# A change to a kernel

A Trainium2 kernel in Tile for eight cores. Each change is traced through the code before it is run; then its result is given, and at the end why.

## The inputs

From the reference program:

~~~python
D_MODEL = 1024
BATCH = 1
SEQ = 512
DEPTH = 2
HEAD_DIM = 64
N_HEADS_A = D_MODEL // HEAD_DIM // 2
N_GROUPS_B = D_MODEL // HEAD_DIM // 2
WIDTH_A = N_HEADS_A * HEAD_DIM
WIDTH_B = N_GROUPS_B * HEAD_DIM
MIX_WIDTH = WIDTH_A + WIDTH_B
MIX_IN_WIDTH = 3 * WIDTH_A + 2 * WIDTH_B
DILATED_PATTERNS = ((128, 1), (512, 4), (2048, 16))
SGU_CHUNK = 128
RWKV_HEADS = D_MODEL // HEAD_DIM
D_DECAY_LORA = 64
D_AAA_LORA = 64
D_MV_LORA = 32
D_GATE_LORA = 160
RWKV_GN_EPS = 64e-5
N_EXPERTS = 16
N_EXPERT_GROUPS = 4
EXPERTS_PER_GROUP = N_EXPERTS // N_EXPERT_GROUPS
TOP_K = 2
D_EXPERT = 256
N_EVEN = (DEPTH + 1) // 2
N_ODD = DEPTH // 2
RMS_EPS = 1e-6
kernel_name = 'hybrid_dilated_sgu_rwkv7_grouped_moe'
~~~

## The kernel

This version passes the check below. Parts that the changes do not touch are left out, as marked.

~~~python
import contextlib
from concourse import mybir
import concourse.bass as bass
BF = mybir.dt.bfloat16
F16 = mybir.dt.float16
F32 = mybir.dt.float32
I32 = mybir.dt.int32
ACT = mybir.ActivationFunctionType
ALU = mybir.AluOpType
AX = mybir.AxisListType
GROUPS = [list(range(8))]
ALL = ("core_a", "core_b", "hbm")
def input_shard_spec():
    return {
        "ada_w": (None, None, None, ALL),
        "ada_b": (None, None, ALL),
        "sgu_norm_g": (None, ALL),
        "sgu_w": (None, ALL, None, None),
        "sgu_b": (None, ALL, None),
        "rwkv_w_rkv": (None, None, None, ALL),
        "rwkv_w0": (None, ALL),
        "rwkv_w2": (None, None, ALL),
# ... lines 23 to 34 left out
def kernel(tc, ins, outs):
    nc = tc.nc
    out = outs[0]
    pids = {"v": nc.vector.partition_id(), "s": nc.sync.partition_id()}
    order = tc.manual_schedule()
    with order, tc.sbuf_pool(name="sb", bufs=1) as sb, tc.psum_pool(name="ps", bufs=7) as pp, tc.psum_pool(name="pw", bufs=1) as pw:
        Kernel(tc, nc, ins, out, sb, pp, pw, pids).run()
class Kernel:
    def __init__(self, tc, nc, ins, out, sb, pp, pw, pid):
        self.tc, self.nc, self.ins, self.out, self.sb, self.pp, self.pid = tc, nc, ins, out, sb, pp, pid
        self.cur = sb
        self.pw = pw
        self.mod = {}
        self.moew = {}
        self.adaw = {}
    def T(self, name, shape, dt=F16, tag=None):
        return self.cur.tile(shape, dt, name=name, tag=tag or name)
    def TP(self, name, shape, dt=F16, tag=None):
        return self.sb.tile(shape, dt, name=name, tag=tag or name)
    @contextlib.contextmanager
    def scope(self, name):
        with self.tc.sbuf_pool(name=name, bufs=1, reuse_waits="tile") as pool:
            self.cur = pool
            yield
        self.cur = self.sb
    def PS(self, name, shape, dt=F32):
        return self.pp.tile(shape, dt, name=name, tag="ps")
    def coll(self, dst, src, **kw):
        tc = self.tc
        with tc.collective(replica_groups=GROUPS, shared_outs=[dst], sems=1) as cc:
            n = cc.remote_dma_broadcast_einops(dst, src, remote_sem=cc.sems[0], **kw)
            cc.wait_inc(cc.sems[0], n, acquire=[dst])
    def load(self, dst, src, after=None):
        d = self.nc.sync.dma_start(out=dst, in_=src)
        if after is not None:
            info = mybir.DependencyInfo(mybir.DependencyClass.Sync, mybir.DependencyReason.DATA)
            self.tc.add_manual_dep(d.ins, after.ins.name, info, reason="prefetch behind an exchange")
        return d
    def warm(self, n, on=None, width=512):
        w = self.pw.tile([128, 512], F32, name="warm", tag="warm")
        for i in range(n):
            src = self.zero16[:, :width]
            if on is not None and i == 0:
                src = on
            self.nc.tensor.matmul(w[:, : src.shape[-1]], self.id16[:], src, start=True, stop=True)
    def consts0(self):
        nc, T = self.nc, self.T
# ... lines 82 to 84 left out
        D = T("dist", [128, 128], F32)
# ... lines 86 to 106 left out
    def consts(self):
        nc, T = self.nc, self.T
# ... lines 109 to 125 left out
        CS = T("CS", [128, 4, 128], F16)
# ... lines 127 to 136 left out
        T, D, le, g = self.T, self.D, self.le, self.nc.gpsimd
# ... lines 138 to 157 left out
        self.SUI = self.TP("SUI", [128, 2, 128], F32)
# ... lines 159 to 161 left out
        self.SUP = self.TP("SUP", [128, 64], F32)
# ... lines 163 to 169 left out
    def attention_bias(self):
        T, v, CS = self.T, self.nc.vector, self.CS
        self.BT = T("BT", [128, 512], F16)
        self.BS = T("BS", [128, 512], F16)
        v.tensor_scalar(self.BT[:], self.CT[:].rearrange("p a b -> p (a b)"), 0.0, -30000.0, ALU.is_equal, ALU.mult)
        v.tensor_scalar(self.BS[:], CS[:].rearrange("p a b -> p (a b)"), 0.0, -30000.0, ALU.is_equal, ALU.mult)
    def load_ada(self, l, s, after=None):
        t = self.TP("adaw%d%d" % (l, s), [128, 8, 384], BF, tag="adaw%d" % s)
        self.load(t[:], self.ins["ada_w"][l, s].rearrange("(p k) n -> p k n", k=8), after)
        self.adaw[l, s] = t
    def load_moe13(self, l, e, after=None):
        ins = self.ins
        if e == 0:
            self.moew[l] = [self.TP("w%d_%d" % (i, l), sh, BF, tag="mw%d" % i) for i, sh in ((1, [128, 2, 8, 256]), (3, [128, 2, 8, 256]), (2, [128, 2, 2, 1024]))]
        w1, w3, w2 = self.moew[l]
        self.load(w1[:, e], ins["moe_w1"][l, e].rearrange("(k p) n -> p k n", p=128), after)
        self.load(w3[:, e], ins["moe_w3"][l, e].rearrange("(k p) n -> p k n", p=128), after)
    def load_moe2(self, l, after=None):
        for e in range(2):
            self.load(self.moew[l][2][:, e], self.ins["moe_w2"][l, e].rearrange("(m p) c -> p m c", p=128), after)
    def loads0(self):
        T, ins, load = self.T, self.ins, self.load
        self.c_b = self.TP("c_b", [128, 8], BF)
        load(self.c_b[:], ins["c"][0].rearrange("(p k) -> p k", k=8))
        self.load_ada(0, 0)
        self.adab = T("adab", [12, 128], BF)
        load(self.adab[:], ins["ada_b"].rearrange("l s (j p) -> (l s j) p", p=128))
        self.xt = T("xt", [128, 4, 1024], BF)
        for b in range(4):
            load(self.xt[:, b, :], ins["x"][0, b * 128 : (b + 1) * 128, :])
    def load_win(self, after):
        self.win = self.T("win", [128, 8, 5, 64], BF)
        for i, seg in enumerate((0, 3, 1, 2, 4)):
            self.load(self.win[:, :, i, :], self.ins["mix_w_in"][0, :, bass.ds(self.pid["s"] * 64 + 512 * seg, 64)].rearrange("(k p) c -> p k c", p=128), after)
    def loads01(self, after):
        T, ins = self.T, self.ins
        def load(d, s_):
            self.load(d, s_, after)
# ... lines 208 to 224 left out
    def loads02(self, after):
        ins = self.ins
        def load(d, s_):
            self.load(d, s_, after)
        self.load_moe13(0, 1, after)
        vec = self.vec
        load(vec[0:48, :], ins["rwkv_mu"][0].rearrange("i (k p) -> (i k) p", p=128))
        load(vec[48:56, :], ins["final_norm_g"].rearrange("(k p) -> k p", p=128))
        for i, n in enumerate(["rwkv_w0", "rwkv_a0", "rwkv_k_k", "rwkv_k_a", "rwkv_ln_w", "rwkv_ln_b"]):
            load(vec[68 + i : 69 + i, :], ins[n][0:1])
        load(vec[74:75, :], ins["rwkv_r_k"].rearrange("a h n -> a (h n)"))
    def load_wout(self, i, after):
        wo = self.ins["mix_w_out"][0, 512 * i : 512 * i + 512].rearrange("(r p) c -> p r c", p=64)
        self.load(self.wout[64 * i : 64 * i + 64], wo, after)
    def load_wrkv(self, i, after):
        if i == 0:
            self.wrkv = self.TP("wrkv", [128, 3, 8, 128], BF)
        self.load(self.wrkv[:, i], self.ins["rwkv_w_rkv"][0, i].rearrange("(k p) n -> p k n", p=128), after)
# ... lines 243 to 255 left out
    def load_wo(self, after):
        self.wo = self.TP("wo", [128, 8, 1024], BF, tag="wproj")
        self.load(self.wo[:], self.ins["rwkv_w_o"][0].rearrange("(k p) c -> p k c", p=128), after)
    def ada_cols(self, sets, name, extra=0):
        nc, T = self.nc, self.T
        n = len(sets)
        ps = self.PS("ps_ada" + name, [128, 3 * n])
        for i, ls in enumerate(sets):
            for j in range(3):
                for k in range(8):
                    nc.tensor.matmul(ps[:, 3 * i + j : 3 * i + j + 1], self.adaw[ls][:, k, j * 128 : (j + 1) * 128],
                                     self.ca[:, k : k + 1], start=k == 0, stop=k == 7)
        mine = self.TP("ada_m" + name, [128, 3 * n + extra], F32)
        i0 = 2 * sets[0][0] + sets[0][1]
        self.ada_mine = nc.vector.tensor_tensor(mine[:, 0 : 3 * n], ps[:], self.adabT[:, 3 * i0 : 3 * (i0 + n)], ALU.add)
        return mine
    def ada_gather(self, mine, name):
        n = mine.shape[-1]
        every = self.TP("ada_e" + name, [128, 8, n], F32)
        self.coll(every[:], mine[:], repeat="R p f -> S p R f")
        return every
    def ada_part(self, sets, name):
        return self.ada_gather(self.ada_cols(sets, name), name)
    def ada_take(self, sets, every):
        nc = self.nc
        for i, ls in enumerate(sets):
            m = self.TP("mod%d%d" % ls, [128, 24], F32)
            nc.vector.tensor_copy(m[:].rearrange("p (r j) -> p r j", j=3), every[:, :, 3 * i : 3 * i + 3])
            nc.vector.tensor_scalar(m[:, 8:16], m[:, 8:16], 1.0, None, ALU.add)
            self.mod[ls] = m
    def squares(self, cs, ts, ps_ms, first, last):
        nc = self.nc
        nc.scalar.activation(self.sq[:, cs, ts], self.X[:, cs, ts], ACT.Square)
        for k in range(cs.start, cs.stop):
            nc.tensor.matmul(ps_ms, self.avg_b[:], self.sq[:, k, ts], start=first and k == cs.start, stop=last and k == cs.stop - 1)
    def rsqrt(self, out, in_, eps, scale=1.0, tmp=None):
        a = self.nc.scalar
        tmp = out if tmp is None else tmp
        a.activation(tmp, in_, ACT.Ln, bias=eps, scale=scale)
        a.activation(out, tmp, ACT.Exp, scale=-0.5)
    def table(self):
        self.nc.scalar.preload_act_table_set("natural_log_exp_and_others")
    def sigmoid(self, out, in_, tmp):
        nc = self.nc
        nc.scalar.activation(tmp, in_, ACT.Exp, scale=-1.0)
        nc.vector.tensor_scalar(tmp, tmp, 1.0, None, ALU.add)
        nc.vector.reciprocal(out, tmp)
    def shift16(self, ls):
        s = self.TP("shift%d%d" % ls, [128, 8], F16)
        self.nc.vector.tensor_copy(s[:], self.mod[ls][:, 0:8])
        return s
    def mixer0(self):
        nc, T, PS = self.nc, self.T, self.PS
        pe, v, a, g = nc.tensor, nc.vector, nc.scalar, nc.gpsimd
        W = self.win
        h0 = self.h0
        ps_qu = PS("ps_qu", [128, 512])
        ps_k = PS("ps_k", [64, 512])
# ... lines 314 to 318 left out
        def vz(t):
            for k in range(8):
                pe.matmul(ps_vz[:, t], h0[:, k, t * 128 : (t + 1) * 128], W[:, k, 3:5, :], start=k == 0, stop=k == 7)
# ... lines 322 to 362 left out
        P = []
# ... lines 364 to 381 left out
        ev = self.ada_gather(mine, "b")
# ... lines 383 to 412 left out
        sh = self.sh0 = self.shift16((0, 1))
        self.router_scale((0, 1))
        self.router_shift((0, 1))
        self.bias = [self.biases(sh, 0, 0)]
        self.warm(2)
        self.project(o_all, self.wout, (0, 0), (0, 1), sh, lambda i: None, 0)
    def router_scale(self, nxt):
        self.rws = self.TP("rws", [128, 8, 16], F32)
        self.nc.vector.tensor_tensor(self.rws[:], self.rw32[:], self.mod[nxt][:, 8:16].unsqueeze(2).to_broadcast([128, 8, 16]), ALU.mult)
    def router_shift(self, nxt):
        pe, v = self.nc.tensor, self.nc.vector
        m = self.mod[nxt]
        ps = self.PS("ps_rc", [64, 16])
        for k in range(8):
            pe.matmul(ps[:], m[:, k : k + 1].to_broadcast([128, 64]), self.rw32[:, k, :], start=k == 0, stop=k == 7)
        self.rc = self.TP("rt_c", [64, 16], F32)
        v.tensor_copy(self.rc[:], ps[:])
        return self.rc
    def project(self, o_all, w, ls, nxt, sh, then, l):
        nc, T, PS = self.nc, self.T, self.PS
        pe, v, a, g = nc.tensor, nc.vector, nc.scalar, nc.gpsimd
        m = self.mod[ls]
        scale = self.mod[nxt][:, 8:16]
# ... lines 436 to 469 left out
        H = self.TP("Hm", [128, 8, 8, 64], F16)
# ... lines 471 to 489 left out
        if l == 0:
# ... lines 491 to 493 left out
            v.tensor_scalar(self.oneka[:], self.vecT[:, 71:72], -1.0, 1.0, ALU.mult, ALU.add)
    def biases(self, sh, l, e):
        pe, v = self.nc.tensor, self.nc.vector
        w1, w3, _ = self.moew[l]
        ps = self.PS("ps_bias", [128, 4])
        for j in range(2):
            for i, w in enumerate((w1, w3)):
                for k in range(8):
                    pe.matmul(ps[:, 2 * j + i : 2 * j + i + 1], w[:, e, k, j * 128 : (j + 1) * 128], sh[:, k : k + 1], start=k == 0, stop=k == 7)
        b = self.TP("bias%d" % e, [128, 4], F32)
        v.tensor_copy(b[:], ps[:])
        return b
    def route(self, s, s2):
        nc, T, PS = self.nc, self.T, self.PS
        pe, v, a, g = nc.tensor, nc.vector, nc.scalar, nc.gpsimd
        a.activation(s2, s2, ACT.Tanh, scale=0.5)
# ... lines 510 to 536 left out
    def moe(self, l, sh):
        nc, T, PS = self.nc, self.T, self.PS
        pe, v, a, g = nc.tensor, nc.vector, nc.scalar, nc.gpsimd
        H = self.H
        w1, w3, w2 = self.moew[l]
        hid = []
        G = T("Gm", [128, 2, 8, 64], F16)
        def gates():
            gb = T("rt_gb", [128, 16, 64], F16)
            for i in range(2):
                ps = PS("ps_g", [128, 8, 64])
                for e in range(8):
                    pe.matmul(ps[:, e, :], self.gt[:, 8 * i + e : 8 * i + e + 1].to_broadcast([64, 128]), self.id16[0:64, 0:64], start=True, stop=True)
                a.activation(gb[:, 8 * i : 8 * i + 8, :], ps[:], ACT.Copy)
            self.coll(G[:], gb[:], rearrange="R p (S e) t -> S p e R t")
# ... lines 552 to 598 left out
            def mm(c, i):
                pe.matmul(pss[c][:], w2[:, i // 2, i % 2, c * 128 : (c + 1) * 128], hid[i][:, :, ts], start=i == 0, stop=i == 3)
# ... lines 601 to 621 left out
        def new(nm, part):
            return T(nm, [128, 8, 8, part[1] - part[0]], F16, tag="%s%d%d" % (nm, l, part[0]))
        def total(part):
            ts, n = slice(*part), part[1] - part[0]
            ps = PS("ps_sum", [128, 8, n])
            for r in range(8):
                pe.matmul(ps[:], self.id16[:], recvs[part][:, r], start=r == 0, stop=r == 7)
            v.tensor_tensor(self.X[:, :, ts], self.X[:, :, ts], ps[:], ALU.add)
# ... lines 630 to 645 left out
    def middle(self, parts, sends, recvs, w2_part, total, scaled, evs):
        T, PS = self.T, self.PS
        pe, v, a = self.nc.tensor, self.nc.vector, self.nc.scalar
        A, B, C = self.parts = parts
# ... lines 650 to 652 left out
        self.Hh = {p: self.Hs[p][:, :, (p[1] - p[0] if p == A else 0) :].rearrange("p k (r t) -> p k r t", t=p[1] - p[0]) for p in parts}
        def squares(p):
            ts = slice(*p)
            a.activation(self.sq[:, :, ts], self.X[:, :, ts], ACT.Square)
        def mean(p):
            pms[p] = PS("ps_ms", [128, p[1] - p[0]])
            for k in range(8):
                pe.matmul(pms[p][:], self.avg_b[:], self.sq[:, k, slice(*p)], start=k == 0, stop=k == 7)
        def norm(p):
            n = p[1] - p[0]
            rs = T("rb", [128, n], F16, tag="rb0%d" % p[0])
            rf = T("rbf", [128, n], F32, tag="rbf%d" % p[0])
            self.rsqrt(rs[:], pms[p][:], self.eps[:, 0:1], tmp=rf[:])
            v.tensor_tensor(self.h1[:, :, slice(*p)], xas[p][:], rs[:].unsqueeze(1).to_broadcast([128, 8, n]), ALU.mult)
# ... lines 667 to 669 left out
            def exchange(p):
                sem, dst = cc.sems[parts.index(p)], recvs[p][:]
                n = cc.remote_dma_broadcast_einops(dst, sends[p][:], remote_sem=sem, rearrange="R p S c t -> S p R c t")
                cc.wait_inc(sem, n, acquire=[dst])
            def gather(p):
                sem, dst = cc.sems[3 + parts.index(p)], self.Hh[p]
                n = cc.remote_dma_broadcast_einops(dst, self.h1[:, :, slice(*p)], remote_sem=sem, repeat="R p k t -> S p k R t")
                cc.wait_inc(sem, n, acquire=[dst])
# ... lines 678 to 708 left out
    def shifted(self, v, lo, hi):
        sh = self.sh1
        if hi == 64:
            self.hfull = self.TP("hfull", [128, 8, 64])
            self.hs = self.TP("hs", [128, 8, 64])
        h, hs = self.hfull, self.hs
        v.tensor_tensor(h[:, :, lo:hi], self.h1[:, :, lo:hi], sh[:].unsqueeze(2).to_broadcast([128, 8, hi - lo]), ALU.add)
        e = min(hi + 1, 64)
        v.tensor_tensor(hs[:, :, lo + 1 : e], h[:, :, lo : e - 1], h[:, :, lo + 1 : e], ALU.subtract)
    def tail(self, parts, sends, recvs, w2_part, total, scaled, evs):
        nc, T, PS = self.nc, self.T, self.PS
# ... lines 720 to 725 left out
        for n, o in own.items():
            v.tensor_reduce(o[:], self.id16[0 : 4 * n, 0 : 4 * n].rearrange("p (a t) -> p t a", t=n), AX.X, ALU.add)
        def squares(p):
            ts = slice(*p)
            a.activation(self.sq[:, :, ts], self.X[:, :, ts], ACT.Square)
        psf, pms, rss = {}, {}, {}
        def turn(p):
            n, ts = size[p], slice(*p)
            psf[p] = PS("ps_fin", [4 * n, 2, 128], F16)
            for j in range(2):
                pe.transpose(psf[p][:, j, :], xas[p][:, j], self.id16[:])
            pms[p] = PS("ps_ms", [4 * n, n])
            for k in range(8):
                pe.matmul(pms[p][:], self.avg_b[:, 0 : 4 * n], self.sq[:, k, ts], start=k == 0, stop=k == 7)
        def pick(p):
            n = size[p]
            rss[p] = T("rb", [4 * n, 1], F32, tag="rb%d" % p[0])
            junk = T("rj", [4 * n, n], F32, tag="rj%d" % p[0])
            v.scalar_tensor_tensor(junk[:], pms[p][:], 1.0, own[n][:], ALU.mult, ALU.mult, accum_out=rss[p][:])
            self.rsqrt(rss[p][:], rss[p][:], self.eps[0 : 4 * n, 0:1])
        def final(p):
            fo = T("fo", [4 * size[p], 2, 128], BF, tag="fo%d" % p[0])
            v.tensor_scalar(fo[:], psf[p][:], rss[p][:], None, ALU.mult)
            return fo
        outs = [recvs[p][:] for p in parts] + [falls[p][:] for p in parts]
        with self.tc.collective(replica_groups=GROUPS, shared_outs=outs, sems=6) as cc:
            def exchange(p):
                sem, dst = cc.sems[parts.index(p)], recvs[p][:]
                n = cc.remote_dma_broadcast_einops(dst, sends[p][:], remote_sem=sem, rearrange="R p S c t -> S p R c t")
                cc.wait_inc(sem, n, acquire=[dst])
            def gather(p, fo):
                sem, dst = cc.sems[3 + parts.index(p)], falls[p][:]
                n = cc.remote_dma_broadcast_einops(dst, fo[:].rearrange("p j c -> p (j c)"), remote_sem=sem, repeat="R p f -> S p R f")
                cc.wait_inc(sem, n, acquire=[dst])
                n = size[p]
                for q in range(4):
                    (nc.sync, nc.scalar)[q % 2 if p == parts[2] else 0].dma_start(out=out[q, p[0] : p[1]], in_=falls[p][n * q : n * q + n])
            A, B, C = parts
# ... lines 764 to 796 left out
        pr = (self.TP("w%dn" % q, [128, 8, 128]), self.TP("w%dm" % q, [128, 8, 128]))
# ... lines 798 to 801 left out
    def lora_weights(self):
        self.lorm = self.TP("lorm", [128, 8, 288])
        for i, lo, hi in ((1, 0, 64), (4, 64, 128), (5, 128, 288)):
            mu = self.vecT[:, 8 * i : 8 * i + 8].unsqueeze(2).to_broadcast([128, 8, hi - lo])
            self.nc.gpsimd.tensor_tensor(self.lorm[:, :, lo:hi], self.lora1[:, :, lo:hi], mu, ALU.mult)
    def mixer1_bias(self):
        PS, pe, v, sh = self.PS, self.nc.tensor, self.nc.vector, self.sh1
        ps_b = PS("ps_b3", [128, 4])
        for q in range(3):
            for k in range(8):
                pe.matmul(ps_b[:, q : q + 1], self.wrkv[:, q, k, :], sh[:, k : k + 1], start=k == 0, stop=k == 7)
        self.b3 = b3 = self.TP("b3", [128, 4], F32)
        v.tensor_copy(b3[:, 0:3], ps_b[:, 0:3])
        v.tensor_tensor(b3[:, 3:4], b3[:, 1:2], self.vecT[:, 70:71], ALU.mult)
    def mixer1_start(self):
        PS, pe = self.PS, self.nc.tensor
        self.p3 = [PS(n, [128, 8, 64]) for n in ("ps_r1", "ps_k1")] + [self.pw.tile([128, 8, 64], F32, name="ps_v1", tag="warm")]
        for p in self.p3:
            pe.matmul(p[:].rearrange("p r t -> p (r t)"), self.id16[:], self.zero16[:], start=True, stop=False, skip_group_check=True)
    def mixer1(self):
        nc, T, PS, vec = self.nc, self.T, self.PS, self.vecT
        pe, v, a, g = nc.tensor, nc.vector, nc.scalar, nc.gpsimd
        W0, A0, KK, KA, LW, LB, RK = (vec[:, 68 + i : 69 + i] for i in range(7))
        Hs, m10, b3 = self.Hs, self.mod[1, 0], self.b3
        parts, Hh = self.parts, self.Hh
        A, B, C = parts
        pr_, pk, pv = self.p3
        Wr, Wk, Wv = self.W
        before = Hs[A][:, :, A[1] - A[0] - 1 : 8 * (A[1] - A[0]) : A[1] - A[0]]
        v.tensor_scalar(before[:, :, 0:1], self.sh1[:].unsqueeze(2), -1.0, None, ALU.mult)
        def proj(p, W, part, mid=None, which=(0, 1)):
            lo, hi = part
            if 0 in which:
                for k in range(8):
                    pe.matmul(p[:, :, lo:hi], W[0][:, k], Hh[part][:, k], start=False, stop=False, skip_group_check=True)
            if 1 not in which:
                return
            if mid:
                mid()
            e = min(hi + 1, 64)
            for k in range(8):
                pe.matmul(p[:, :, lo + 1 : e], W[1][:, k], Hh[part][:, k, :, 0 : e - lo - 1], start=False, stop=part == C and k == 7, skip_group_check=True)
            if part == A:
                for k in range(8):
                    pe.matmul(p[:, :, 0:1], W[1][:, k], before[:, k].unsqueeze(2), start=False, stop=False, skip_group_check=True)
        h, hs = self.hfull, self.hs
        self.shifted(v, *C)
        hpm = T("hprevm", [128, 8, 8], F32)
        hp = T("hprev", [128, 8], F32)
        v.tensor_tensor(hpm[:], before, self.mine8[:].unsqueeze(1).to_broadcast([128, 8, 8]), ALU.mult)
        v.tensor_reduce(hp[:], hpm[:], AX.X, ALU.add)
        v.tensor_tensor(hp[:], hp[:], m10[:, 0:8], ALU.add)
        v.tensor_tensor(hs[:, :, 0:1], hp[:].unsqueeze(2), h[:, :, 0:1], ALU.subtract)
        proj(pk, Wk, A, which=(0,))
        ps = PS("ps_l", [128, 3, 64])
        groups = [(0, 64, 0), (64, 128, 64), (128, 256, 0), (256, 288, 0)]
        pe.matmul(ps[:].rearrange("p i t -> p (i t)"), self.id16[:], self.zero16[:, 0:192], start=True, stop=False, skip_group_check=True)
        for L, x_ in ((self.lora1, h), (self.lorm, hs)):
            for i, (lo, hi, p0) in enumerate(groups):
                for k in range(8):
                    pe.matmul(ps[p0 : p0 + hi - lo, max(0, i - 1), :], L[:, k, lo:hi], x_[:, k, :], start=False, stop=k == 7 and x_ is hs, skip_group_check=True)
        hid = T("lhid", [128, 3, 64])
        g.memset(hid[:, 2, :], 0.0)
        E1 = T("E1", [128, 8, 66])
        g.memset(E1[:, :, 1:2], 1.0)
        a.preload_act_table_set("sigmoid_and_others")
        a.activation(hid[0:64, 0, :], ps[0:64, 0, :], ACT.Tanh)
        a.activation(hid[:, 1, :], ps[:, 1, :], ACT.Sigmoid)
        a.activation(hid[0:32, 2, :], ps[0:32, 2, :], ACT.Sigmoid)
        v.tensor_copy(hid[64:128, 0, :], ps[64:128, 0, :])
        hid_all = T("lhid_all", [128, 8, 3, 64])
        self.coll(hid_all[:], hid[:], repeat="R p i t -> S p R i t")
        proj(pk, Wk, A, which=(1,))
        proj(pk, Wk, B)
        proj(pk, Wk, C, which=(0,))
        ps_k = pk[:].rearrange("p r t -> p (r t)")
        ps_w = PS("ps_w", [128, 512])
        i0 = pe.matmul(ps_w[:], self.wa2[0:64], hid_all[0:64, :, 0, :], start=True, stop=True)
# ... lines 880 to 882 left out
        pe.matmul(ps_a[:], self.wa2[64:128], hid_all[64:128, :, 0, :], start=True, stop=True)
        proj(pk, Wk, C, which=(1,))
        sw = T("sw", [128, 512], F32)
        a.activation(sw[:], ps_w[:], ACT.Sigmoid, bias=W0)
        kk = T("kk", [128, 512])
        a.activation(kk[:], ps_k, ACT.Identity, scale=KK, bias=b3[:, 3:4])
        at = T("at", [128, 512])
        a.activation(at[:], ps_a[:], ACT.Sigmoid, bias=A0)
        self.table()
        c = T("cum", [128, 512], F32)
        v.tensor_tensor_scan(c[:], self.reset[:].rearrange("p a b -> p (a b)"), sw[:], 0.0, ALU.mult, ALU.add)
        c3 = c[:].rearrange("p (a b) -> p a b", b=64)
        sq = T("kk2", [128, 512], BF)
        v.tensor_tensor(sq[:], kk[:], kk[:], ALU.mult)
        ps_n = PS("ps_n", [128, 512])
        proj(pr_, Wr, A)
        proj(pr_, Wr, B, lambda: pe.matmul(ps_n[:], self.bdb16[:], sq[:], start=True, stop=True))
        proj(pr_, Wr, C)
        proj(pv, Wv, A)
        chat = T("chat", [128, 8, 64], F32)
        g.tensor_tensor(chat[:], c3[:, :, 63:64].to_broadcast([128, 8, 64]), c3, ALU.subtract)
        KD = 0.6065306597126334
        E2 = T("E2", [128, 512], BF)
        E4 = T("E4", [128, 512])
        rn = T("rn", [128, 512], F32)
        a.activation(rn[:], ps_n[:], ACT.Ln, bias=self.eps[:, 3:4], scale=float(2.0**20))
        a.activation(rn[:], rn[:], ACT.Exp, bias=self.eps[:, 2:3], scale=-0.5)
        a.activation(E1[:, :, 2:66], c3, ACT.Exp, scale=-KD)
        a.activation(E2[:], c[:], ACT.Exp, scale=KD)
        k2 = T("k2", [128, 512])
        v.tensor_scalar(k2[:], at[:], KA, self.oneka[:], ALU.mult, ALU.add)
        v.scalar_tensor_tensor(kk[:], rn[:], 1e12, kk[:], ALU.min, ALU.mult)
        AR = T("AR", [128, 4, 2, 128])
        Eb = E1[:].rearrange("p (a c) t -> p a c t", c=2)
        split = "p (a c t) -> p a c t"
        Bt = T("Bt", [128, 512], BF)
        bb = T("bb", [128, 512])
        v.tensor_tensor(bb[:], kk[:], at[:], ALU.mult)
        v.tensor_tensor(AR[:, :, 0].rearrange("p a (c t) -> p a c t", c=2), kk[:].rearrange(split, c=2, t=64), Eb[:, :, :, 1:65], ALU.mult)
        v.tensor_tensor(Bt[:], bb[:], E2[:], ALU.mult)
        a.activation(E4[:], chat[:].rearrange("p a b -> p (a b)"), ACT.Exp, scale=-KD)
        rT = T("rT", [128, 512])
        a.activation(rT[:], pr_[:].rearrange("p r t -> p (r t)"), ACT.Identity, bias=b3[:, 0:1])
        Dc = T("Dc", [128, 8], F32)
        a.activation(Dc[:], c3[:, :, 63], ACT.Exp, scale=-KD)
        Kt = T("Kt", [128, 512], BF)
        Bh = T("Bh", [128, 512])
        Kh = T("Kh", [128, 512])
        vT = T("vT", [128, 512])
        def tokmajor(nm, src):
            p = PS("ps_t" + nm, [128, 4, 128], F16)
            for t in range(4):
                pe.transpose(p[:, t, :], AR[:, t, 0, :] if src is None else src[:, t * 128 : (t + 1) * 128], self.id16[:])
            return p
        Btok, Ktok, Vtok = (T(x + "tok", [128, 4, 128]) for x in "BKV")
        U0, W0t = (T(x, [128, 4, 2, 64]) for x in ("U0", "W0"))
        CP = [slice(64 * cc, 64 * cc + 64) for cc in range(2)]
        PR, MR = ([T("P%s%d" % (n, h_), [128, 4, 128]) for h_ in range(2)] for n in ("R", "M"))
        MA, PT, Pm = ([T("%s%d" % (n, h_), [128, 4, 64]) for h_ in range(2)] for n in ("MA", "PT", "Pm"))
        Sn = [T("S0", [128, 4, 64], tag="Sn%d0" % h_) for h_ in range(2)]
        def pair(dst, L, i, h_):
            hp = CP[h_]
            p = PS("ps_pair", [128, 4, 128])
            for tb in range(4):
                pe.matmul(p[:, tb], L[hp, tb * 128 : (tb + 1) * 128], AR[hp, tb, i], start=True, stop=True)
            v.tensor_tensor(dst[h_][:], p[:], self.SUI[:, i, :].unsqueeze(1).to_broadcast([128, 4, 128]), ALU.mult)
        def pair_a(dst, L, h_, mask):
            hp = CP[h_]
            p = PS("ps_pa", [128, 4, 64])
            for tb in range(4):
                for cc in range(2):
                    t0 = tb * 128 + cc * 64
                    pe.matmul(p[CP[cc], tb], L[hp, t0 : t0 + 64], AR[hp, tb, 0, CP[cc]], start=True, stop=True)
            v.tensor_tensor(dst[h_][:], p[:], mask.unsqueeze(1).to_broadcast([128, 4, 64]), ALU.mult)
        def normal(h_):
            p = PS("ps_L", [128, 4, 64], F16)
            for tb in range(4):
                for cp in CP:
                    pe.transpose(p[cp, tb, :], PT[h_][cp, tb, :], self.id16[cp, cp])
            a.activation(Pm[h_][:], p[:], ACT.Copy)
        def product(p, x, y):
            for tb in range(4):
                for cp in CP:
                    pe.matmul(p[cp, tb, :], x[cp, tb, :], y[cp, tb, :], start=True, stop=True)
        def start_sum(h_):
            g.tensor_tensor(Sn[h_][:], PT[h_][:], self.idp[:].unsqueeze(1).to_broadcast([128, 4, 64]), ALU.add)
        def square(h_, lev):
            pm, pt = Pm[h_], PT[h_]
            npt = npm = None
            p3 = PS("ps_pm", [128, 4, 64])
            product(p3, pt, pm)
            npm = T("Pmn", [128, 4, 64], tag="Pmn%d%d" % (h_, lev % 3))
            if h_:
                v.tensor_copy(npm[:], p3[:])
            else:
                a.activation(npm[:], p3[:], ACT.Copy)
            if lev < 4:
                p2 = PS("ps_pt", [128, 4, 64])
                product(p2, pm, pt)
                npt = T("PTn", [128, 4, 64], tag="PTn%d%d" % (h_, lev % 3))
                a.activation(npt[:], p2[:], ACT.Copy)
            Pm[h_], PT[h_] = npm, npt
        def grow(h_, lev):
            p = PS("ps_S", [128, 4, 64])
            product(p, Pm[h_], Sn[h_])
            n = T("Sn", [128, 4, 64], tag="Sn%d%d" % (h_, lev % 2))
            v.tensor_tensor(n[:], p[:], Sn[h_][:], ALU.add)
            Sn[h_] = n
        def wstart():
            p = PS("ps_mv", [128, 4, 2, 64])
            for h_ in range(2):
                for tb in range(4):
                    for cp in CP:
                        pe.matmul(p[cp, tb, h_, :], MA[h_][cp, tb, :], Vtok[cp, tb, CP[h_]], start=True, stop=True)
            a.activation(W0t[:], p[:], ACT.Copy)
        pair_a(PT, Bt, 0, self.SUP[:])
        pair_a(PT, Bt, 1, self.SUP[:])
        proj(pv, Wv, B, which=(0,))
        normal(0)
        normal(1)
        start_sum(0)
        start_sum(1)
        v.scalar_tensor_tensor(k2[:], ps_k, b3[:, 1:2], k2[:], ALU.add, ALU.mult)
        GT = [T("GT%d" % cc, [128, 4, 128]) for cc in range(2)]
        g.memset(GT[0][:], 0.0)
        g.tensor_tensor(Bh[:], bb[:], E4[:], ALU.mult)
        proj(pv, Wv, B, which=(1,))
        square(0, 0)
        square(1, 0)
        v.tensor_tensor(Kt[:], k2[:], E2[:], ALU.mult)
        v.tensor_tensor(AR[:, :, 1].rearrange("p a (c t) -> p a c t", c=2), rT[:].rearrange(split, c=2, t=64), Eb[:, :, :, 2:66], ALU.mult)
        mine = self.ada_cols([(1, 1)], "d")
        i0 = self.ada_mine
        self.load_wo(i0)
        self.load_moe13(1, 1, i0)
        self.load_moe2(1, i0)
        ev = self.ada_gather(mine, "d")
        g.tensor_tensor(Kh[:], k2[:], E4[:], ALU.mult)
        pr = T("pr", [128, 512])
        bdrk = T("bdrk", [128, 128])
        g.tensor_tensor(pr[:], rT[:], k2[:], ALU.mult)
        g.tensor_scalar(bdrk[:], self.bd16[:], RK, None, ALU.mult)
        bv = T("bv", [128, 512])
        for lev in range(1, 6):
            for h_ in range(2):
                grow(h_, lev)
                if lev < 5:
                    square(h_, lev)
            if lev == 1:
                proj(pv, Wv, C)
                a.activation(vT[:], pv[:].rearrange("p r t -> p (r t)"), ACT.Identity, bias=b3[:, 2:3])
            if lev == 2:
                pair_a(MA, Kt, 0, self.SUP[:])
                pair_a(MA, Kt, 1, self.SUP[:])
                p = PS("ps_tV", [128, 4, 128])
                for tb in range(4):
                    pe.matmul(p[:, tb, :], vT[:, tb * 128 : (tb + 1) * 128], self.cen16[:], start=True, stop=True)
                a.activation(Vtok[:], p[:], ACT.Copy)
            if lev == 3:
                a.activation(U0[:].rearrange("p t h n -> p t (h n)"), tokmajor("A", None)[:], ACT.Copy, scale=-1.0)
                pair(PR, Bt, 1, 0)
            if lev == 4:
                wstart()
                a.activation(Btok[:], tokmajor("B", Bh)[:], ACT.Copy)
                pair(PR, Bt, 1, 1)
        a.activation(Ktok[:], tokmajor("K", Kh)[:], ACT.Copy)
        U2, W2 = ([T("%s%d" % (n, q), [128, 2, 2, 64]) for q in range(2)] for n in ("Uf", "Wf"))
        def solve(p, src, q):
            for t in range(2):
                for h_ in range(2):
                    for cp in CP:
                        pe.matmul(p[cp, t, h_, :], Sn[h_][cp, 2 * q + t, :], src[cp, 2 * q + t, h_, :], start=True, stop=True)
        for q in range(2):
            p = PS("ps_u", [128, 2, 2, 64])
            solve(p, U0, q)
            v.tensor_copy(U2[q][:], p[:])
            p = PS("ps_uw", [128, 2, 2, 64])
            solve(p, W0t, q)
            a.activation(W2[q][:], p[:], ACT.Copy)
        Hc = [[T("Hc%d%d" % (q, cc), [128, 2, 64]) for cc in range(2)] for q in range(2)]
        bdb = self.bd[:].unsqueeze(1).to_broadcast([128, 2, 128])
        def trans(cc, q):
            p = PS("ps_gt", [128, 2, 128])
            for t in range(2):
                pe.matmul(p[:, t], U2[q][CP[cc], t].rearrange("p h n -> p (h n)"), Btok[CP[cc], 2 * q + t, :], start=True, stop=True)
            ts = slice(2 * q, 2 * q + 2)
            if cc:
                v.tensor_tensor(GT[1][:, ts], p[:], bdb, ALU.mult)
            else:
                for hp in CP:
                    a.activation(GT[0][hp, ts, hp], p[hp, :, hp], ACT.Copy)
        def inject(cc, q):
            p = PS("ps_hc", [128, 2, 64])
            cp = CP[cc]
            for h_ in range(2):
                hp = CP[h_]
                for t in range(2):
                    tb = 2 * q + t
                    pe.matmul(p[hp, t, :], Btok[cp, tb, hp], W2[q][cp, t, h_, :], start=True, stop=False)
                    pe.matmul(p[hp, t, :], Ktok[cp, tb, hp], Vtok[cp, tb, hp], start=False, stop=True)
            a.activation(Hc[q][cc][:], p[:], ACT.Copy)
        trans(1, 0)
        inject(0, 0)
        inject(1, 0)
        trans(0, 0)
        trans(1, 1)
        inject(0, 1)
        inject(1, 1)
        trans(0, 1)
        gT, g2T, bf = (T(n, [128, 512]) for n in ("gT", "g2T", "bvf"))
        Q = T("Q", [128, 4, 128])
        def read(q):
            p = PS("ps_q1", [128, 2, 128])
            for h_ in range(2):
                for t in range(2):
                    pe.matmul(p[CP[h_], t, :], U2[q][:, t, h_, :], PR[h_][:, 2 * q + t, :], start=True, stop=True)
            ts = slice(2 * q, 2 * q + 2)
            v.tensor_tensor(Q[:, ts], p[:], AR[:, ts, 1, :], ALU.add)
        def gate():
            ps_g = PS("ps_g1", [128, 512])
            pe.matmul(ps_g[:], self.g2[:, 0], hid_all[:, :, 1, :], start=True, stop=False)
            pe.matmul(ps_g[:], self.g2[0:32, 1], hid_all[0:32, :, 2, :], start=False, stop=True)
            a.activation(gT[:], ps_g[:], ACT.Copy)
            a.activation(g2T[:], ps_g[:], ACT.Copy, scale=LW)
        def bonus():
            ps_b = PS("ps_b", [128, 512])
            pe.matmul(ps_b[:], bdrk[:], pr[:], start=True, stop=True)
            a.activation(bf[:], ps_b[:], ACT.Copy)
            g.tensor_tensor(bv[:], bf[:], vT[:], ALU.mult)
        yt = []
        def start(q):
            ps_y = PS("ps_yw", [128, 2, 128])
            yt.append(ps_y)
            pe.matmul(ps_y[:].rearrange("p a b -> p (a b)"), self.id16[:], self.zero16[:, 0:256], start=True, stop=False, skip_group_check=True)
        def within(tb):
            for h_ in range(2):
                pe.matmul(yt[tb // 2][CP[h_], tb % 2], Vtok[:, tb, CP[h_]], MR[h_][:, tb, :], start=False, stop=False, skip_group_check=True)
        oT = T("oT1", [128, 8, 64])
        o2 = oT[:].rearrange("p s t -> p (s t)")
        def inner(tb):
            q, t = tb // 2, tb % 2
            for h_ in range(2):
                hp = CP[h_]
                pe.matmul(yt[q][hp, t], W2[q][:, t, h_, :], PR[h_][:, tb, :], start=False, stop=False, skip_group_check=True)
        def squares(lo, hi):
            y = yt[lo // 256][:].rearrange("p a b -> p (a b)")[:, lo % 256 : lo % 256 + hi - lo]
            y2 = T("y2", [128, hi - lo], BF, tag="y2%d" % lo)
            a.activation(y2[:], y, ACT.Square)
            yg = T("yg", [128, hi - lo], tag="yg%d" % lo)
            v.tensor_tensor(yg[:], y, g2T[:, lo:hi], ALU.mult)
            return lo, hi, yg, y2
        def variance(lo, hi, yg, y2):
            ps_v2 = PS("ps_var", [128, hi - lo])
            pe.matmul(ps_v2[:], self.bda16[:], y2[:], start=True, stop=True)
            rf = T("rv", [128, hi - lo], F32, tag="rv%d" % lo)
            rv = T("rv16", [128, hi - lo], tag="rv16%d" % lo)
            self.rsqrt(rv[:], ps_v2[:], self.eps[:, 1:2], tmp=rf[:])
            return yg, rv
        def finish(parts):
            for lo, hi, yg, rv in parts:
                v.tensor_tensor(yg[:], yg[:], rv[:], ALU.mult)
            for lo, hi, yg, rv in parts:
                v.tensor_tensor(o2[:, lo:hi], yg[:], bv[:, lo:hi], ALU.add)
        st = {1: Hc[0][0][:, 0, :]}
        def outer(ch):
            tb, cc = ch // 2, ch % 2
            for hp in CP:
                pe.matmul(yt[ch // 4][hp, tb % 2, CP[cc]], st[ch][hp], Q[hp, tb, CP[cc]], start=False, stop=ch % 4 == 3 and hp is CP[1], skip_group_check=True)
        for ch in range(1, 7):
            tb, cc = ch // 2, ch % 2
            p = PS("ps_sc", [128, 64])
            pe.matmul(p[:], self.id16[:], Hc[tb // 2][cc][:, tb % 2, :], start=True, stop=False)
            pe.matmul(p[:], GT[cc][:, tb, :], st[ch], start=False, stop=True)
            st[ch + 1] = T("Sst", [128, 64], tag="Sst%d" % ch)
            v.scalar_tensor_tensor(st[ch + 1][:], st[ch], Dc[:, ch : ch + 1], p[:], ALU.mult, ALU.add)
            st[ch + 1] = st[ch + 1][:]
            if ch == 1:
                read(0)
                pair(MR, Kt, 1, 0)
                pair(MR, Kt, 1, 1)
            if ch == 2:
                bonus()
                start(0)
                inner(0)
                outer(1)
            if ch == 3:
                read(1)
                gate()
                inner(1)
                within(0)
                within(1)
                outer(2)
                outer(3)
            if ch == 4:
                v.scalar_tensor_tensor(bv[:], bv[:], LB, gT[:], ALU.add, ALU.mult)
                y_a = squares(0, 256)
                start(1)
                inner(2)
                within(2)
                outer(4)
            if ch == 5:
                y_a = variance(*y_a)
                outer(5)
                inner(3)
                within(3)
                y_b = squares(256, 384)
                self.ada_take([(1, 1)], ev)
                sh = self.shift16((1, 1))
                self.router_scale((1, 1))
            if ch == 6:
                outer(6)
        outer(7)
        y_c = squares(384, 512)
        y_b = variance(*y_b)
        y_c = variance(*y_c)
        finish([(0, 256, *y_a)])
        finish([(256, 384, *y_b), (384, 512, *y_c)])
        self.router_shift((1, 1))
        self.bias = [self.biases(sh, 1, 0)]
        o_all = T("o_all1", [128, 8, 64])
        self.coll(o_all[:], oT[:], rearrange="R p S t -> S p R t")
        self.project(o_all, self.wo, (1, 0), (1, 1), sh, lambda i: None, 1)
        return sh
    def first(self):
        nc, T, PS = self.nc, self.T, self.PS
        pe, v, a, g = nc.tensor, nc.vector, nc.scalar, nc.gpsimd
        self.loads0()
# ... lines 1210 to 1219 left out
        v.tensor_copy(self.adabT[:], psa[:])
        ev = self.ada_part([(0, 0)], "a")
        self.consts_late()
        i0 = self.ada_mine
# ... lines 1224 to 1235 left out
        v.tensor_tensor(ss[:, 3:4], ss[:, 3:4], ss[:, 4:5], ALU.add)
        self.rsqrt(ss[:, 0:4], ss[:, 0:4], self.eps[:, 0:1], scale=1.0 / 1024)
        for b in range(4):
            v.tensor_scalar(dg[:, b], self.id16[:], ss[:, b : b + 1], None, ALU.mult)
# ... lines 1240 to 1252 left out
    def run(self):
        with self.scope("s0"):
            self.first()
        with self.scope("s1"):
            self.moe(0, self.sh0)
        with self.scope("s2"):
            sh = self.mixer1()
        with self.scope("s3"):
            self.moe(1, sh)
~~~

## The check

Each version is built for the chip and then run in the instruction-level simulator with its race detector on. The run must end, and the outputs must be finite and agree with the reference within bounds. A version can fail by a data race, a semaphore race, a deadlock, NaN or inf, wrong values, a read of memory that it has not written, or a refusal by the build. The simulator fills memory that was never written with NaN and refuses most reads of bytes that still belong to an earlier tile. Tile gives a tile its slot at its first write; tiles of one tag take their slots in the order in which the code first writes them, while other ready work may be reordered; a deadlock over slots is found when the kernel is built.

## Change 1, to the kernel above

~~~diff
--- before.py
+++ after.py
@@ -864,6 +864,8 @@
         g.memset(hid[:, 2, :], 0.0)
         E1 = T("E1", [128, 8, 66])
         g.memset(E1[:, :, 1:2], 1.0)
+        GT = [T("GT%d" % cc, [128, 4, 128]) for cc in range(2)]
+        g.memset(GT[0][:], 0.0)
         a.preload_act_table_set("sigmoid_and_others")
         a.activation(hid[0:64, 0, :], ps[0:64, 0, :], ACT.Tanh)
         a.activation(hid[:, 1, :], ps[:, 1, :], ACT.Sigmoid)
@@ -898,7 +900,7 @@
         proj(pr_, Wr, A)
         proj(pr_, Wr, B, lambda: pe.matmul(ps_n[:], self.bdb16[:], sq[:], start=True, stop=True))
         proj(pr_, Wr, C)
-        proj(pv, Wv, A)
+        proj(pv, Wv, A, which=(0,))
         chat = T("chat", [128, 8, 64], F32)
         g.tensor_tensor(chat[:], c3[:, :, 63:64].to_broadcast([128, 8, 64]), c3, ALU.subtract)
         KD = 0.6065306597126334
@@ -972,7 +974,7 @@
             p3 = PS("ps_pm", [128, 4, 64])
             product(p3, pt, pm)
             npm = T("Pmn", [128, 4, 64], tag="Pmn%d%d" % (h_, lev % 3))
-            if h_:
+            if h_ and lev < 4:
                 v.tensor_copy(npm[:], p3[:])
             else:
                 a.activation(npm[:], p3[:], ACT.Copy)
@@ -995,57 +997,56 @@
                     for cp in CP:
                         pe.matmul(p[cp, tb, h_, :], MA[h_][cp, tb, :], Vtok[cp, tb, CP[h_]], start=True, stop=True)
             a.activation(W0t[:], p[:], ACT.Copy)
-        pair_a(PT, Bt, 0, self.SUP[:])
-        pair_a(PT, Bt, 1, self.SUP[:])
-        proj(pv, Wv, B, which=(0,))
-        normal(0)
-        normal(1)
-        start_sum(0)
-        start_sum(1)
-        v.scalar_tensor_tensor(k2[:], ps_k, b3[:, 1:2], k2[:], ALU.add, ALU.mult)
-        GT = [T("GT%d" % cc, [128, 4, 128]) for cc in range(2)]
-        g.memset(GT[0][:], 0.0)
-        g.tensor_tensor(Bh[:], bb[:], E4[:], ALU.mult)
-        proj(pv, Wv, B, which=(1,))
-        square(0, 0)
-        square(1, 0)
-        v.tensor_tensor(Kt[:], k2[:], E2[:], ALU.mult)
-        v.tensor_tensor(AR[:, :, 1].rearrange("p a (c t) -> p a c t", c=2), rT[:].rearrange(split, c=2, t=64), Eb[:, :, :, 2:66], ALU.mult)
         mine = self.ada_cols([(1, 1)], "d")
         i0 = self.ada_mine
         self.load_wo(i0)
         self.load_moe13(1, 1, i0)
         self.load_moe2(1, i0)
         ev = self.ada_gather(mine, "d")
-        g.tensor_tensor(Kh[:], k2[:], E4[:], ALU.mult)
+        pair_a(PT, Bt, 0, self.SUP[:])
+        pair_a(PT, Bt, 1, self.SUP[:])
+        proj(pv, Wv, A, which=(1,))
+        normal(0)
+        normal(1)
+        start_sum(0)
+        start_sum(1)
+        v.scalar_tensor_tensor(k2[:], ps_k, b3[:, 1:2], k2[:], ALU.add, ALU.mult)
+        proj(pv, Wv, B, which=(0,))
+        square(0, 0)
+        square(1, 0)
+        proj(pv, Wv, B, which=(1,))
+        v.tensor_tensor(Kt[:], k2[:], E2[:], ALU.mult)
+        g.tensor_tensor(AR[:, :, 1].rearrange("p a (c t) -> p a c t", c=2), rT[:].rearrange(split, c=2, t=64), Eb[:, :, :, 2:66], ALU.mult)
         pr = T("pr", [128, 512])
         bdrk = T("bdrk", [128, 128])
         g.tensor_tensor(pr[:], rT[:], k2[:], ALU.mult)
         g.tensor_scalar(bdrk[:], self.bd16[:], RK, None, ALU.mult)
-        bv = T("bv", [128, 512])
+        g.tensor_tensor(Bh[:], bb[:], E4[:], ALU.mult)
+        g.tensor_tensor(Kh[:], k2[:], E4[:], ALU.mult)
+        bv, bf = (T(n, [128, 512]) for n in ("bv", "bvf"))
         for lev in range(1, 6):
             for h_ in range(2):
                 grow(h_, lev)
                 if lev < 5:
                     square(h_, lev)
             if lev == 1:
-                proj(pv, Wv, C)
-                a.activation(vT[:], pv[:].rearrange("p r t -> p (r t)"), ACT.Identity, bias=b3[:, 2:3])
-            if lev == 2:
+                proj(pv, Wv, C, which=(0,))
                 pair_a(MA, Kt, 0, self.SUP[:])
                 pair_a(MA, Kt, 1, self.SUP[:])
+            if lev == 2:
+                proj(pv, Wv, C, which=(1,))
+                a.activation(vT[:], pv[:].rearrange("p r t -> p (r t)"), ACT.Identity, bias=b3[:, 2:3])
+            if lev == 3:
+                a.activation(U0[:].rearrange("p t h n -> p t (h n)"), tokmajor("A", None)[:], ACT.Copy, scale=-1.0)
                 p = PS("ps_tV", [128, 4, 128])
                 for tb in range(4):
                     pe.matmul(p[:, tb, :], vT[:, tb * 128 : (tb + 1) * 128], self.cen16[:], start=True, stop=True)
                 a.activation(Vtok[:], p[:], ACT.Copy)
-            if lev == 3:
-                a.activation(U0[:].rearrange("p t h n -> p t (h n)"), tokmajor("A", None)[:], ACT.Copy, scale=-1.0)
-                pair(PR, Bt, 1, 0)
             if lev == 4:
                 wstart()
                 a.activation(Btok[:], tokmajor("B", Bh)[:], ACT.Copy)
-                pair(PR, Bt, 1, 1)
         a.activation(Ktok[:], tokmajor("K", Kh)[:], ACT.Copy)
+        pair(PR, Bt, 1, 0)
         U2, W2 = ([T("%s%d" % (n, q), [128, 2, 2, 64]) for q in range(2)] for n in ("Uf", "Wf"))
         def solve(p, src, q):
             for t in range(2):
@@ -1059,6 +1060,9 @@
             p = PS("ps_uw", [128, 2, 2, 64])
             solve(p, W0t, q)
             a.activation(W2[q][:], p[:], ACT.Copy)
+        pair(PR, Bt, 1, 1)
+        ps_b = PS("ps_b", [128, 512])
+        pe.matmul(ps_b[:], bdrk[:], pr[:], start=True, stop=True)
         Hc = [[T("Hc%d%d" % (q, cc), [128, 2, 64]) for cc in range(2)] for q in range(2)]
         bdb = self.bd[:].unsqueeze(1).to_broadcast([128, 2, 128])
         def trans(cc, q):
@@ -1081,6 +1085,13 @@
                     pe.matmul(p[hp, t, :], Btok[cp, tb, hp], W2[q][cp, t, h_, :], start=True, stop=False)
                     pe.matmul(p[hp, t, :], Ktok[cp, tb, hp], Vtok[cp, tb, hp], start=False, stop=True)
             a.activation(Hc[q][cc][:], p[:], ACT.Copy)
+        mraw = [T("mraw%d" % h_, [128, 4, 128]) for h_ in range(2)]
+        def pair_m(h_):
+            p = PS("ps_pair", [128, 4, 128])
+            for tb in range(4):
+                pe.matmul(p[:, tb], Kt[CP[h_], tb * 128 : (tb + 1) * 128], AR[CP[h_], tb, 1], start=True, stop=True)
+            a.activation(mraw[h_][:], p[:], ACT.Copy)
+            g.tensor_tensor(MR[h_][:], mraw[h_][:], self.SUI[:, 1, :].unsqueeze(1).to_broadcast([128, 4, 128]), ALU.mult)
         trans(1, 0)
         inject(0, 0)
         inject(1, 0)
@@ -1089,7 +1100,7 @@
         inject(0, 1)
         inject(1, 1)
         trans(0, 1)
-        gT, g2T, bf = (T(n, [128, 512]) for n in ("gT", "g2T", "bvf"))
+        gT, g2T = (T(n, [128, 512]) for n in ("gT", "g2T"))
         Q = T("Q", [128, 4, 128])
         def read(q):
             p = PS("ps_q1", [128, 2, 128])
@@ -1104,11 +1115,6 @@
             pe.matmul(ps_g[:], self.g2[0:32, 1], hid_all[0:32, :, 2, :], start=False, stop=True)
             a.activation(gT[:], ps_g[:], ACT.Copy)
             a.activation(g2T[:], ps_g[:], ACT.Copy, scale=LW)
-        def bonus():
-            ps_b = PS("ps_b", [128, 512])
-            pe.matmul(ps_b[:], bdrk[:], pr[:], start=True, stop=True)
-            a.activation(bf[:], ps_b[:], ACT.Copy)
-            g.tensor_tensor(bv[:], bf[:], vT[:], ALU.mult)
         yt = []
         def start(q):
             ps_y = PS("ps_yw", [128, 2, 128])
@@ -1147,7 +1153,7 @@
         def outer(ch):
             tb, cc = ch // 2, ch % 2
             for hp in CP:
-                pe.matmul(yt[ch // 4][hp, tb % 2, CP[cc]], st[ch][hp], Q[hp, tb, CP[cc]], start=False, stop=ch % 4 == 3 and hp is CP[1], skip_group_check=True)
+                pe.matmul(yt[ch // 4][hp, tb % 2, CP[cc]], st[ch][hp], Q[hp, tb, CP[cc]], start=False, stop=False, skip_group_check=True)
         for ch in range(1, 7):
             tb, cc = ch // 2, ch % 2
             p = PS("ps_sc", [128, 64])
@@ -1157,39 +1163,38 @@
             v.scalar_tensor_tensor(st[ch + 1][:], st[ch], Dc[:, ch : ch + 1], p[:], ALU.mult, ALU.add)
             st[ch + 1] = st[ch + 1][:]
             if ch == 1:
+                a.activation(bf[:], ps_b[:], ACT.Copy)
+                g.tensor_tensor(bv[:], bf[:], vT[:], ALU.mult)
                 read(0)
-                pair(MR, Kt, 1, 0)
-                pair(MR, Kt, 1, 1)
+                pair_m(0)
             if ch == 2:
-                bonus()
+                pair_m(1)
+                read(1)
                 start(0)
+                outer(1)
                 inner(0)
-                outer(1)
             if ch == 3:
-                read(1)
                 gate()
+                g.tensor_scalar(bv[:], bv[:], LB, None, ALU.add)
+                g.tensor_tensor(bv[:], bv[:], gT[:], ALU.mult)
                 inner(1)
-                within(0)
-                within(1)
                 outer(2)
                 outer(3)
             if ch == 4:
-                v.scalar_tensor_tensor(bv[:], bv[:], LB, gT[:], ALU.add, ALU.mult)
+                start(1)
+                within(0)
+                within(1)
                 y_a = squares(0, 256)
-                start(1)
                 inner(2)
-                within(2)
                 outer(4)
             if ch == 5:
                 y_a = variance(*y_a)
+                within(2)
                 outer(5)
+                y_b = squares(256, 384)
+            if ch == 6:
                 inner(3)
                 within(3)
-                y_b = squares(256, 384)
-                self.ada_take([(1, 1)], ev)
-                sh = self.shift16((1, 1))
-                self.router_scale((1, 1))
-            if ch == 6:
                 outer(6)
         outer(7)
         y_c = squares(384, 512)
@@ -1197,6 +1202,9 @@
         y_c = variance(*y_c)
         finish([(0, 256, *y_a)])
         finish([(256, 384, *y_b), (384, 512, *y_c)])
+        self.ada_take([(1, 1)], ev)
+        sh = self.shift16((1, 1))
+        self.router_scale((1, 1))
         self.router_shift((1, 1))
         self.bias = [self.biases(sh, 1, 0)]
         o_all = T("o_all1", [128, 8, 64])
~~~

### Trace

**Step 1. The hunks in order.**
- `GT` tiles and the `GT[0]` memset move up, beside `E1`.
- `proj(pv, Wv, A)` now runs `which=(0,)` first and `which=(1,)` later. `pv` sits in the `pw` bank, tag "warm".
- `square`: at `h_`=1, lev 4, the copy goes to ACT.
- `ada_cols`, the loads and `ada_gather` "d" move ahead of `pair_a`. `AR[:, :, 1]` moves to GpSimd. `Bh` and `Kh` move, and `bvf` is created earlier.
- Level loop: `MA` goes to lev 1, `vT` to lev 2, `Vtok` to lev 3, and the `PR` pairs come after the loop.
- `ps_b` is written after the solves. `bonus` is removed.
- New `mraw0/1` and `pair_m`. `read`, `start`, `within`, `outer` and `squares` are reordered. `outer` never sets `stop`.
- `ada_take`, `shift16` and `router_scale` move after `finish`.

**Step 2. GT.** Does anything write `GT[0]` between the early memset and `trans(0, q)`? No printed line does. `trans(0, 0)` and `trans(0, 1)` write only the diagonal blocks `GT[0][hp, ts, hp]`, and the zeros remain elsewhere. `GT[1]` is written whole by the masked multiply. Closed.

**Step 3. pv.** Is every contribution added once, before the read? The sequence is A/0, then A/1, B/0, B/1, then C/0 at lev 1 and C/1 at lev 2. `vT` reads directly after C/1. The opening zero matmul in `mixer1_start` has `start=True`, and the rest have `start=False`, so the sums commute. A/1 also does column 0 from `before`, which nothing printed rewrites. No printed `mixer1` line calls `warm`, so the tag is not contested here.

**Step 4. PSUM slots.** Tag "ps" has seven slots, taken at first write from released ones. At `pair_a(PT, Bt, 1, ...)` the tiles still waiting for a reader are `pk` (read by the `k2` line), the previous `ps_pa` and this one. `pr_` was drained by `rT`. From the solves on, `ps_b` is held across eight transient tiles (four `ps_gt`, four `ps_hc`) until `bf` at ch 1. Each transient has its reader right behind it, so two or three are live. At ch 4, `yt[0]`, `yt[1]` and `ps_sc` are live. Seven is never approached.

**Step 5. ada "d".** `ps_ada` is filled, then `i0` on VectorE produces `mine`. The three loads carry a dependency on that instruction. `ev` is now read only after `finish`, and then `ada_take`, `sh`, `rws`, `router_shift` and `biases(sh, 1, 0)` follow in definition order. Whether `adaw11` has arrived is a load in unseen lines, ordered by tile tracking. Nothing printed between the old and new places reads `wo` or `moew[1]`.

**Step 6. GpSimd operands.** `AR[:, :, 1]`, `rT` and `Eb` are SBUF tiles, as are `bv`, `gT`, `bf`, `vT`, `mraw` and `SUI`. The Trainium skill's PSUM page bars GpSimd from PSUM, and none of these is there. `LB` is a `[128, 1]` column used like `RK` in `bdrk`. `AR[..., 1]` is written before `pr`, `pair(PR, ...)`, `pair_m` and `read` use it.

**Step 7. The level loop.** `Kt` is written before lev 1, where `MA` reads it. `vT` (lev 2) precedes `ps_tV` (lev 3), and `Vtok` and `MA` precede `wstart` (lev 4). `Bh` precedes `tokmajor("B", Bh)`. `PR[0]` and `PR[1]` are both complete before `read(0)` at ch 1. Names and order hold.

**Step 8. yt accumulation.** ch 2 runs `start(0)`, `outer(1)`, `inner(0)`. ch 3 runs `inner(1)`, `outer(2)`, `outer(3)`. ch 4 runs `start(1)`, `within(0)`, `within(1)`, then `squares(0, 256)`. All terms of `yt[0]` are in before that read; chunk 0 needs no state term. For columns 256 to 383: `inner(2)`, `outer(4)`, `within(2)`, `outer(5)`, then the read. For the rest: `inner(3)`, `within(3)`, `outer(6)`, `outer(7)`, then `y_c`. `Q` of tb 2 comes from `read(1)` at ch 2.

Does the missing `stop` matter? The Trainium skill's PSUM page says `last_mm` has no observable effect and that a synchronised read inside a group is allowed. The old `squares(256, 384)` already read before the closing matmul. Closed.

**Step 9. pair_m and its range.** The old form was `v.tensor_tensor(dst[h_][:], p[:], self.SUI[:, i, :]...)`: fp32 PSUM times the mask, rounded to F16 afterwards. The new form is `a.activation(mraw[h_][:], p[:], ACT.Copy)` with `mraw[h_]` from `T("mraw%d" % h_, [128, 4, 128])`, whose default is F16. The mask follows on GpSimd. So the unmasked 128×128 products now pass through F16.

How large are the masked entries? Row s carries `Kt = k2 * E2`, with `E2 = exp(KD * c)`. Column t carries `rT * E1`, with `E1 = exp(-KD * c)`. The entry scales as exp(KD·(c_s − c_t)). For kept entries (s ≤ t in a chunk) this is at most 1. For s after t it grows. The scan runs over 64 tokens per chunk, so s=63, t=0 gives about exp(0.6065·63·σ), where σ is a mean of `sw`.
- σ=0.1: e^3.8, about 46.
- σ=0.25: e^9.6, about 14,000; a dot over 64 channels of about 8 gives over 100,000.
- σ=0.5: e^19, about 2e8.

F16 ends at 65504, about e^11.1. The last two overflow. Cross-chunk entries, late in chunk 0 against early in chunk 1, have the same size.

**Step 10. Does the data reach that range?** `rwkv_w0` and its draw are not printed. The types speak: the default of `T` is F16, yet `E2`, `Bt` and `Kt` are explicitly BF, the format for values beyond F16's top. Against that, `E1` is F16 and has lost its precision by about e^-16, so a passing kernel suggests KD·c at a chunk's end not far above that. Between e^11 and e^16 the raw products still exceed 65504. A slow decay (σ below about 0.15) would stay inside.

**Step 11. Consequence of overflow.** An overflowing copy gives inf in `mraw`, and the multiply by a 0 in `SUI` gives inf·0 = NaN in `MR`. `within` contracts all 128 rows of `MR[h_][:, tb, :]`, so the NaN enters `yt`, then `oT` and the output. The Trainium skill does not say that ACT saturates on an F16 write. `SUI`'s values are set in left-out lines; its use as a multiplicative triangular mask implies zeros.

**Step 12. Weighing.** Order, slots, operand placement and accumulation all close. One open fault remains: `mraw` in F16 before masking. It depends on the decay range, which the BF choice for `E2`, `Bt` and `Kt` suggests is wide. The forecast is NaN or inf from `mraw` and the zero mask. A pass remains possible if decays are slow.

Verdict before the run: it produces NaN or inf (chance of passing: 39 in 100).

### Result

The version produced NaN or inf.

~~~text
concourse.bass_interp.WorkerFailure: Worker process crashed during simulation: 7 (exit code 1)
Worker 7 raised bass_rust.NonfiniteError: mraw0_2228 has 1 nonfinite elements, 0.00152587890625%
~~~

## Trying a fix

Step 9 found it: `mraw0_2228` is the `h_` = 0 tile that `pair_m` fills unmasked in default F16. The reported 0.00152587890625% is 1 of 128·512 elements, past 65504. The copy needs float32's exponent range; BF supplies it at unchanged tile size.

~~~diff
--- before.py
+++ after.py
@@ -1086,5 +1086,5 @@
                     pe.matmul(p[hp, t, :], Ktok[cp, tb, hp], Vtok[cp, tb, hp], start=False, stop=True)
             a.activation(Hc[q][cc][:], p[:], ACT.Copy)
-        mraw = [T("mraw%d" % h_, [128, 4, 128]) for h_ in range(2)]
+        mraw = [T("mraw%d" % h_, [128, 4, 128], BF) for h_ in range(2)]
         def pair_m(h_):
             p = PS("ps_pair", [128, 4, 128])
~~~

Unmasked products grow at most by about exp(38), far inside BF's range, so the zero mask yields zeros. Tile size, slots and order stay as they were. Kept entries gain a further BF rounding beside that of `Kt`, which should stay within bounds. A single overflowing element suggests the other values were ordinary. The remaining risk is a fault in the reordered tail that this stop hid. Chance of passing: 87 in 100.

The patched version passed the check.

The run confirms that BF for `mraw` removes the non-finite value and that the outputs stay within bounds; the patched version was not run on a chip. The patch cures the fault and keeps every move of the change. It gives up mantissa bits in the kept entries. The forecast's zeros in the mask rest on left-out lines. The other printed pair products, in `pair`, `pair_a` and `trans`, are masked as they leave PSUM, or only their kept blocks are copied.

## Why change 1 failed

The deciding rule is F16's top of 65504, applied with the default dtype of `T`: a value has to fit the dtype of every tile that it is stored in, even if a later mask discards it. Before the change `pair(MR, Kt, 1, h_)` multiplied the fp32 PSUM by the mask in one VectorE instruction and rounded to F16 afterwards, so these products were never stored unmasked. That the overflowing element is one the mask discards is likely; the message does not give its position.

On a chip the code shows harm where the copy overflows to inf: inf times any mask value is inf or NaN, it lands in `MR`, and `within` contracts it into `yt`. The chip was not run.

The trace in hindsight. Step 9 decided it.

Step 4 is false in "held across eight transient tiles": `ps_sc` of ch 1 is also written before `bf` reads `ps_b`, so nine; the slot finding stands.

Step 6 is false in naming `pr` among the users of `AR[..., 1]`: the `pr` line reads `rT` and `k2`. The order of the other users stands.

Step 10 is loose in "Between e^11 and e^16 the raw products still exceed 65504": e^11 is about 59,900, so the factor alone crosses near e^11.1, and the raw product also depends on the dot over the channels.

The sample decays in step 9 and the dtype argument in step 10 were guesses, since the decay inputs are not printed. The result settles that the range is reached, by one element of the reported tile. Step 11's zeros in `SUI` rest on left-out lines, but any mask value leaves inf non-finite. The patched version passed, so the check finds no second fault behind this one.

To carry over. When a change stores a product in F16 before a multiplicative mask that used to be applied to the fp32 PSUM, bound the entries that the mask discards, not only those it keeps.
